# A change to a kernel

A Trainium2 kernel in raw Bass. Each change is traced through the code before it is run; then its result is given, and at the end why.

## The inputs

From the reference program:

~~~python
D_MODEL = 1024
BATCH = 1
SEQ = 512
DEPTH = 1
HEAD_DIM = 64
RWKV_WIDTH = D_MODEL // 2
RWKV_HEADS = RWKV_WIDTH // HEAD_DIM
DECAY_LORA = 64
ICLR_LORA = 64
RWKV_GN_EPS = 64e-5
NSA_WIDTH = D_MODEL // 4
NSA_HEADS = NSA_WIDTH // HEAD_DIM
N_BRANCH = 3
CMP_BLOCK = 32
CMP_STRIDE = 16
SEL_BLOCK = 64
SEL_TOPK = 16
WINDOW = 512
MEM_LEN = 256
MEM_WIDTH = D_MODEL // 4
MEM_HEADS = 4
MEM_HEAD_DIM = MEM_WIDTH // MEM_HEADS
MIX_WIDTH = RWKV_WIDTH + NSA_WIDTH + MEM_WIDTH
ROPE_THETA = 500000.0
ROPE_DIM = HEAD_DIM // 4
Q_BLOCK = 128
NORM_EPS = 1e-6
NEG_INF = -1e30
FORCE_SCORE = 1e4
RWKV_SIZES = (RWKV_WIDTH, RWKV_WIDTH, RWKV_WIDTH, RWKV_WIDTH, DECAY_LORA, ICLR_LORA)
NSA_SIZES = (NSA_WIDTH, NSA_WIDTH, NSA_HEADS * N_BRANCH) + (HEAD_DIM,) * 6
MEM_SIZES = (MEM_WIDTH, MEM_WIDTH)
RWKV_COLS = sum(RWKV_SIZES)
NSA_COLS = sum(NSA_SIZES)
MEM_COLS = sum(MEM_SIZES)
IN_COLS = RWKV_COLS + NSA_COLS + MEM_COLS
DEPTH_2 = 2
CHUNK = 64
QBLOCK = 128
EPS = 1e-6
SB_DH = 64
def setup_inputs(seed=0):
    out = dict(first_inputs(seed))
    for name, value in second_inputs(seed + 1).items():
        if name != "x":
            out[name + "_2"] = value
    return out
def setup_inputs(seed=0):
    import zlib
    import numpy as np
    out = dict(_drawn_inputs(seed))
    spreads = {}
    factors = {'rwkv_w_up': 8.0,
     'rwkv_k_k': 3.803,
     'rwkv_ln_w': 3.191,
     'rwkv_ln_b': 6.769,
     'nsa_gate_b': 4.463,
     'nsa_out_g': 2.962,
     'mem_out_g': 2.835,
     'ev_norm_2': 3.02,
     'diff_lq1_2': 8.0,
     'diff_subln_2': 5.265,
     'mla_g_cq_2': 8.0,
     'mla_g_ckv_2': 8.0,
     'od_norm_2': 6.231,
     'xa_norm_2': 8.0,
     'xa_mem_norm_2': 8.0,
     'final_norm_2': 2.845}
    for name, (base, spread) in spreads.items():
        noise = np.random.default_rng([zlib.crc32(name.encode()), seed]).standard_normal(out[name].shape)
        drawn = base * np.exp(spread * noise) if base else spread * noise
        out[name] = jnp.asarray(drawn.astype(out[name].dtype))
    for name, factor in factors.items():
        out[name] = (out[name] * factor).astype(out[name].dtype)
    return out
~~~

## The kernel

This version passes the check below. Parts that the changes do not touch are left out, as marked.

~~~python
from contextlib import ExitStack
from itertools import zip_longest
import concourse.bass as bass
from concourse import mybir
F32 = mybir.dt.float32
F32R = mybir.dt.float32r
ALU = mybir.AluOpType
ACT = mybir.ActivationFunctionType
AX = mybir.AxisListType.X
P = 128
T = 512
ND = 8
# ... lines 13 to 22 left out
CCOLS = [("ident", 128), ("ones", 128), ("blk", 128), ("ntri", 128), ("nones", 128), ("causal", 128),
# ... lines 24 to 31 left out
COFF, CN = offsets(CCOLS)
class Counts:
    def __init__(self, sems, banks):
        self.sems, self.banks = sems, banks
        self.at, self.release = {}, {}
# ... lines 37 to 44 left out
    def tell(self, eng, *key, frees=None):
        self.n[eng] += 1
        self.at[eng, key] = self.n[eng]
        if frees is not None:
            self.release[frees] = (eng, key)
        return self.sems[eng], 1
    def also(self, eng, *key):
        self.at[eng, key] = self.n[eng]
    def done(self, eng, *key):
        return self.sems[eng], 0 if self.counting else self.at[eng, key]
    def own(self, eng):
        return self.sems[eng], self.n[eng]
# ... lines 57 to 74 left out
    def bank(self, *key):
        return self.banks[self.where[key]]
    def unit(self, name, u):
# ... lines 78 to 105 left out
    return ap.unsqueeze(1).to_broadcast([128, n, ap.shape[1]])
def mm(pe, out, lhsT, rhs, start, stop):
    return pe.matmul(out, lhsT, rhs, start=start, stop=stop, skip_group_check=True)
def tr(pe, M, out, in_):
    n = in_.shape[0]
    return pe.transpose(out, in_, M.C("ident")[0:n, 0:n])
def round_unit(K, M, a, u):
    a.wait_ge(*K.landed(f"raw{u % 4}", u // 4 + 1))
    if u >= 3:
        a.wait_ge(*K.done("pe", "unit", u - 3))
    a.activation(M.wr[u % 3][:, 0:1024], M.raw[u % 4], ACT.Copy).then_inc(*K.tell("act", "hi", u))
# ... lines 117 to 129 left out
def dense(K, M, pe, key, name, unit, hi, lo, nk=8, m=(0, 128), n=T, wk=0, fresh=None, same=None, last=True):
# ... lines 131 to 143 left out
        done = mm(pe, out, w_lo, hi[k], False, k == nk - 1)
# ... lines 145 to 148 left out
def split_hi(K, M, a, name, i, src, hi, gcol, width=T):
    a.activation(hi, src, ACT.Copy, scale=gcol).then_inc(*K.tell("act", *name, "hi", i))
# ... lines 151 to 154 left out
def square(K, a, name, i, src, acc, tmp, scale=1.0):
# ... lines 156 to 163 left out
def stats_tensor(K, M, pe, name, acc, n=T, last=7, ones="ones"):
# ... lines 165 to 174 left out
    K.table = "log"
def rsqrt(K, a, name, dst, src, scale, bias, frees):
    log_table(K, a)
    a.activation(dst, src, ACT.Ln, bias=bias, scale=scale).then_inc(*K.tell("act", *name, "ln", frees=frees))
    a.wait_ge(*K.own("act"))
    a.activation(dst, dst, ACT.Exp, scale=-0.5).then_inc(*K.tell("act", *name, "R"))
def stats_scalar(K, M, a, name, R, d, n=T):
    a.wait_ge(*K.done("pe", *name, "ss"))
    rsqrt(K, a, name, R, K.bank(*name, "ss")[:, 0:n], 1.0 / d, M.PV("eps6"), (*name, "ss"))
def tanh(K, a, out, in_, scale=1.0, bias=0.0):
    K.table = "exp"
    return a.activation(out, in_, ACT.Tanh, scale=scale, bias=bias)
def evac(K, M, v, key, dst, R, m=128, scale=None):
    v.wait_ge(*K.done("pe", *key))
    v.wait_ge(*K.own("dve"))
    if scale is not None:
        v.scalar_tensor_tensor(out=dst, in0=K.bank(*key)[0:m, 0:dst.shape[1]], scalar=scale, in1=R, op0=ALU.mult,
                               op1=ALU.mult).then_inc(*K.tell("dve", *key, frees=key))
        return
    v.tensor_tensor(dst, K.bank(*key)[0:m, 0:dst.shape[1]], R, ALU.mult).then_inc(
        *K.tell("dve", *key, frees=key))
def turn_tensor(K, M, pe, key, src, m=128):
# ... lines 197 to 200 left out
        done = tr(pe, M, b[:, j * m:j * m + m], src[0:m, j * 128:j * 128 + 128])
    done.then_inc(*K.tell("pe", *key, "t"))
def turn_scalar(K, a, key, dst, m=128):
    a.wait_ge(*K.done("pe", *key, "t"))
    a.activation(dst, K.bank(*key, "t")[:, 0:4 * m], ACT.Copy).then_inc(
        *K.tell("act", *key, "t", frees=(*key, "t")))
class Item:
# ... lines 208 to 216 stand in the diff
        if len(self.heads) * nk <= T:
            return tiles[n % 2][0][:, hh * nk:hh * nk + nk]
        return tiles[n % 2][hh][:, 0:nk]
    def banks(self, n):
        return [self.heads] if len(self.heads) * self.items[n].nk <= T else [[hh] for hh in self.heads]
def head_tensor(K, M, pe, h):
    end = len(h.items)
    for step in range(end + 2):
# ... lines 225 to 239 left out
        if n >= 0:
# ... lines 241 to 248 left out
            cs = slice(item.i * 128, item.i * 128 + 128)
            for j in range(item.nk // 128):
                for hh in h.heads:
                    pt = h.place(h.pt, n, hh)
# ... lines 253 to 258 left out
        if 0 <= n < end:
            nk = h.items[n].nk
            pe.wait_ge(*K.done("dve", *h.key, "pr", n))
            for g, group in enumerate(h.banks(n)):
                b = K.take(*h.key, "t", n, g)
                pe.wait_ge(*K.clear(*h.key, "t", n, g))
                for z, hh in enumerate(group):
                    pr = h.place(h.pr, n, hh)
                    for j in range(0, nk, 128):
# ... lines 268 to 273 stand in the diff
        n = step - 1
        if 0 <= n < end:
            item, st = h.items[n], h.st[n % 2]
# ... lines 277 to 283 left out
            for hh in h.heads:
                pr = h.place(h.pr, n, hh)
                v.tensor_scalar(pr, pr, st[:, 6 + hh:7 + hh], None, ALU.mult).then_inc(
                    *K.tell("dve", *h.key, "pr", n))
        n = step
        if n < end:
# ... lines 290 to 306 stand in the diff
    for step in range(end + 2):
        n = step
        if n < end:
            nk, st = h.items[n].nk, h.st[n % 2]
            a.wait_ge(*K.done("dve", *h.key, "nmax", n))
            if n >= 2:
# ... lines 313 to 319 stand in the diff
            nk = h.items[n].nk
            if n >= 2:
                a.wait_ge(*K.done("pe", *h.key, "pv", n - 2))
            for g, group in enumerate(h.banks(n)):
                a.wait_ge(*K.done("pe", *h.key, "t", n, g))
                dst = h.pt[n % 2][0][:, 0:len(group) * nk] if len(group) > 1 else h.place(h.pt, n, group[0])
                a.activation(dst, K.bank(*h.key, "t", n, g)[:, 0:len(group) * nk], ACT.Copy).then_inc(
                    *K.tell("act", *h.key, "pt", n, frees=(*h.key, "t", n, g)))
        yield
def silu_scalar(K, a, key, src, tmp):
    a.wait_ge(*K.done("dve", *key))
    tanh(K, a, tmp, src, scale=0.5).then_inc(*K.tell("act", *key, "th"))
# ... lines 332 to 352 left out
def memory_split_scalar(K, M, a, name, mem, gname, hi, acc, tmp, which=range(ND)):
# ... lines 354 to 357 left out
def memory_split_vector(K, M, v, name, mem, gname, hi, lo, acc, tmp, which=range(ND)):
# ... lines 359 to 361 left out
def memory_tensor(K, M, pe, name, wname, n, hi, lo, acc, tmp):
    first = True
    for a in range(0, n, 2):
        for u in (a, a + 1):
# ... lines 366 to 368 left out
            first = False
# ... lines 370 to 393 left out
def memory_scalar(K, M, a, name, n, vap, R):
    first = True
    for a0 in range(0, n, 2):
        for u in (a0, a0 + 1):
# ... lines 398 to 400 left out
            first = False
            yield
        for u in (a0, a0 + 1):
# ... lines 404 to 406 left out
            a.wait_ge(*K.done("pe", *name, "vt", u))
            a.activation(vap(0, u), b[:, 0:128], ACT.Copy).then_inc(*K.tell("act", *name, "vt0", u))
            a.activation(vap(1, u), b[:, 128:256], ACT.Copy).then_inc(
                *K.tell("act", *name, "vt", u, frees=(*name, "vt", u)))
N0, M0 = ("n", 0), ("m", 0)
def start_tensor(K, M, pe):
    pe.wait_ge(*K.landed("cst", 2))
    b = K.take("lam")
    pe.wait_ge(*K.done("dve", "lqk"))
    mm(pe, b[:, 0:2], M.C("ones")[0:64, :], M.ls[0:64, 0:2], True, True).then_inc(*K.tell("pe", "lam"))
def start_vector(K, M, v):
    g = M.first
    v.wait_ge(*K.landed("cst", 2))
# ... lines 420 to 427 left out
    v.tensor_scalar(M.omm, M.PV("mu", 0, 17), -1.0, 1.0, ALU.mult, ALU.add).then_inc(*K.tell("dve", "omm"))
# ... lines 429 to 432 left out
def start_scalar(K, M, a):
    g = M.first
    a.wait_ge(*K.landed("cst", 2))
    for i in range(ND):
        a.wait_ge(*K.landed(f"x{i}", 1))
        split_hi(K, M, a, N0, i, M.X[i], M.hi[0][i], M.PV("norm_in_g", i))
        if i == 1:
            round_unit(K, M, a, 0)
        square(K, a, N0, i, M.X[i], g.x_acc, g.x_tmp)
    round_unit(K, M, a, 1)
def first_memory_tensor(K, M, pe):
    g = M.first
    yield
    yield
    yield from memory_tensor(K, M, pe, M0, "w_mem_kv", 2, g.mem_hi, g.mem_lo, g.mem_acc, g.mem_vtmp)
def first_memory_vector(K, M, v):
    g = M.first
# ... lines 450 to 487 left out
def half(x):
    return slice(x * 64, x * 64 + 64)
def masks_vector(K, M, v):
    v.wait_ge(*K.landed("rm", 3))
    for tile in M.lm2:
        masks = r3(tile, 4)
        v.tensor_copy(masks[64:128, :, 0:64], masks[64:128, :, 64:128]).then_inc(*K.tell("dve", "masks"))
    v.wait_ge(*K.own("dve"))
    for q in range(2):
        v.tensor_copy(M.first.eye[half(q), :], M.C("ident")[half(q), half(q)]).then_inc(*K.tell("dve", "eye"))
QUARTERS = [(c, h, q) for c in range(4) for h in range(2) for q in range(2)]
def inverse_tensor(K, M, pe, k, L):
    for c in range(4):
        for h in range(2):
# ... lines 502 to 517 left out
        done = mm(pe, K.bank(*k, "ti", h)[half(q), c * 64:c * 64 + 64], L.KR(c, 0)[half(h), half(q)],
                  L.a[half(h), at:at + 64], c == 0, True)
# ... lines 520 to 555 left out
        done = mm(pe, K.bank(*k, "th", h)[half(h), at:at + 64], L.Xt[half(h), at:at + 64],
                  L.Z[half(h), q * 256 + c * 64:q * 256 + c * 64 + 64], c == 0 and q == 0, True)
# ... lines 558 to 572 left out
        done = tr(pe, M, b[:, c * 128:c * 128 + 128], L.TH[:, c * 128:c * 128 + 128])
# ... lines 574 to 696 left out
        cs = slice(c * 128, c * 128 + 128)
# ... lines 698 to 749 left out
    k, sh, st = ("rw", i), M.first, L.st
# ... lines 751 to 772 left out
        cs = slice(c * 128, c * 128 + 128)
# ... lines 774 to 801 left out
    for half, base in enumerate((L.kr0, L.kr1)):
# ... lines 803 to 854 left out
def rwkv_scalar(K, M, a, i, L):
    k, st = ("rw", i), L.st
# ... lines 857 to 862 left out
    for name, x, bias in (("w", L.sg, M.w0h), ("a", L.a, M.a0h)):
# ... lines 864 to 870 left out
    a.activation(L.Sx, L.Sx, ACT.Exp, scale=-DECAY_C).then_inc(*K.tell("act", *k, "Ex"))
    a.activation(L.sg, L.S, ACT.Exp, scale=DECAY_C).then_inc(*K.tell("act", *k, "E2"))
    a.wait_ge(*K.own("act"))
    a.activation(L.S, L.S, ACT.Exp, scale=-DECAY_C).then_inc(*K.tell("act", *k, "E"))
# ... lines 875 to 878 left out
    a.activation(L.tmp, L.tmp, ACT.Exp, scale=-0.5).then_inc(*K.tell("act", *k, "kn"))
# ... lines 880 to 884 left out
    for name, dst, scale in (("vt", L.vt, 1.0), ("kt", L.kt, 1.0), ("bt", L.bt, -1.0)):
# ... lines 886 to 890 left out
    for c in range(4):
        cs = slice(c * 128, c * 128 + 128)
# ... lines 893 to 916 left out
def rope_vector(K, v, key, src, dst, cos, sin, tmp, made=None):
# ... lines 918 to 926 left out
def nsa_tensor(K, M, pe):
# ... lines 928 to 942 left out
    before = None
    for key, u, src in (("q0", 17, s.q[0]), ("q1", 18, s.q[1]), ("ks", 24, s.ks), ("kw", 25, s.kw), ("vsw", 26, s.tmp2)):
# ... lines 945 to 952 left out
        before = (key,), "rot_n", src, K.done("dve", key)
# ... lines 954 to 963 left out
    for h in range(4):
        hp = slice((h % 2) * 64, (h % 2) * 64 + 64)
# ... lines 966 to 973 left out
def nsa_vector(K, M, v):
    s, R = M.nsa, M.first.R
# ... lines 976 to 979 left out
    for half in range(2):
# ... lines 981 to 992 left out
    before = None
    for key, src, dst in (("q0", s.q[0], s.qr[0]), ("q1", s.q[1], s.qr[1]), ("ks", s.ks, s.ks), ("kw", s.kw, s.kw),
# ... lines 995 to 1004 left out
        before = (key,), src, dst
        weight_lo(K, M, v)
# ... lines 1007 to 1012 stand in the diff
    v.wait_ge(*K.done("act", "gl", "t"))
    for tt in range(4):
        v.tensor_tensor(gl3[:, tt, :], gl3[:, tt, :], M.PV("gate_b", 0, 12), ALU.add).then_inc(
            *K.tell("dve", "gl", "bias"))
# ... lines 1017 to 1021 left out
    v.wait_ge(*K.landed("cmask", 1))
    v.wait_ge(*K.done("pe", "cs"))
    for h in range(4):
        v.tensor_tensor(cp3[:, h * 4:h * 4 + 4, :], bv[h % 2][:, h * 4:h * 4 + 4, :], cma, ALU.add).then_inc(
# ... lines 1026 to 1053 left out
def nsa_scalar(K, M, a):
# ... lines 1055 to 1060 left out
    for key in ("q0", "q1", "ks", "kw", "vsw"):
# ... lines 1062 to 1072 left out
    a.wait_ge(*K.done("dve", "cs", "sub"))
    a.activation(cp3, cp3, ACT.Exp, scale=0.125).then_inc(*K.tell("act", "cs", "e"))
    yield
    yield
def nsa_heads(M, z):
# ... lines 1078 to 1081 left out
    items = []
    for br, k in enumerate((s.ks, s.kw)):
        for i in range(4):
            items.append(Item(i, i * 128 + 128,
                              [[(s.qr[z][hp, i * 128:i * 128 + 128], k[hp, 0:i * 128 + 128])] for hp in rows],
# ... lines 1087 to 1093 stand in the diff
    K.take("nsao", z, bank=6)
    pe.wait_ge(*K.done("dve", "cp"))
    for hh in range(2):
# ... lines 1097 to 1105 left out
    for hh in range(2):
# ... lines 1107 to 1130 left out
    for hh in range(2):
# ... lines 1132 to 1145 left out
def mem_heads(M, z):
    s = M.memh
    rows = [slice(0, 64), slice(64, 128)]
# ... lines 1149 to 1155 stand in the diff
    yield
    K.take("memo", z, bank=7)
# ... lines 1158 to 1161 left out
    block_norm_tensor(K, M, pe, ("memy", z), s.pr[1][0])
    yield
    yield
# ... lines 1165 to 1171 stand in the diff
    v.tensor_copy(y, K.bank("memo", z)).then_inc(*K.tell("dve", "memo", z, frees=("memo", z)))
    weight_lo(K, M, v)
    evac(K, M, v, ("mgt", z), s.q, M.first.R)
# ... lines 1175 to 1196 left out
def first_layer(rwkv, nsa, heads, memory, mem, then=()):
# ... lines 1198 to 1210 left out
class Next:
    def __init__(self, name, gname, hi, lo):
        self.name, self.gname, self.hi, self.lo = name, gname, hi, lo
def residual_tensor(K, M, pe, key, wname, u0, hi, lo, fresh=None):
    for u in range(ND):
        dense(K, M, pe, (*key, u), wname, u0 + u, hi, lo, fresh=fresh if u == 0 else None)
def residual_vector(K, M, v, key, nxt=None, squares=None):
# ... lines 1218 to 1226 left out
def residual_scalar(K, M, a, key, nxt=None, squares=None):
# ... lines 1228 to 1266 left out
def factors_scalar(K, M, a):
# ... lines 1268 to 1270 left out
    a.activation(g.t, g.t, ACT.Ln, bias=M.PV("eps6"), scale=1.0 / 1024).then_inc(*K.tell("act", *EV, "ln"))
    a.wait_ge(*K.own("act"))
    a.activation(g.t, g.t, ACT.Exp, scale=-0.5).then_inc(*K.tell("act", *EV, "r"))
# ... lines 1274 to 1284 stand in the diff
        dense(K, M, pe, (*k, n), "ev_w_in", u, hi, lo)
# ... lines 1286 to 1289 left out
    for step in range(6):
        i = step
        if i < 4:
            nk = (i + 1) * 128
# ... lines 1294 to 1312 left out
        if 0 <= i < 4:
            b = K.take(*k, "t", i)
            pe.wait_ge(*K.clear(*k, "t", i))
            pe.wait_ge(*K.done("dve", *k, "pr", i))
# ... lines 1317 to 1323 left out
    mm(pe, b, M.C("ones"), L.sq, True, True).then_inc(*K.tell("pe", *k, "ss"))
    yield
# ... lines 1326 to 1335 stand in the diff
        i = step - 1
        if 0 <= i < 4:
            nk, st, pr = (i + 1) * 128, L.st[i % 2], L.pr[i % 2]
# ... lines 1339 to 1342 left out
            v.tensor_scalar(pr[:, 0:nk], pr[:, 0:nk], st[:, 4:5], None, ALU.mult).then_inc(
                *K.tell("dve", *k, "p1", i))
            v.wait_ge(*K.own("dve"))
            v.scalar_tensor_tensor(out=pr[:, 0:nk], in0=L.pr2[:, 0:nk], scalar=st[:, 5:6], in1=pr[:, 0:nk],
                                   op0=ALU.mult, op1=ALU.add).then_inc(*K.tell("dve", *k, "pr", i))
        i = step
        if i < 4:
# ... lines 1350 to 1364 stand in the diff
        yield
    yield
    v.wait_ge(*K.done("act", *k, "ss", "R"))
    v.scalar_tensor_tensor(out=M.Y[h], in0=M.Y[h], scalar=M.ls[:, 5:6], in1=L.sq, op0=ALU.mult,
                           op1=ALU.mult).then_inc(*K.tell("dve", "Y", 1, h))
    yield
def diff_scalar(K, M, a, h, L):
# ... lines 1372 to 1376 left out
    for step in range(6):
        i = step
        if i < 4:
            nk, st = (i + 1) * 128, L.st[i % 2]
            if i >= 1:
                a.wait_ge(*K.done("dve", *k, "pr", i - 1))
            a.wait_ge(*K.done("dve", *k, "nmax", i))
            if i >= 2:
# ... lines 1385 to 1391 stand in the diff
            nk = (i + 1) * 128
# ... lines 1393 to 1395 left out
            a.activation(L.pt[i % 2][:, 0:nk], K.bank(*k, "t", i)[:, 0:nk], ACT.Copy).then_inc(
                *K.tell("act", *k, "pt", i, frees=(*k, "t", i)))
        if step == 5:
            a.wait_ge(*K.done("dve", *k, "o"))
            a.activation(L.sq, M.Y[h], ACT.Square).then_inc(*K.tell("act", *k, "sq"))
# ... lines 1401 to 1407 left out
    stats_tensor(K, M, pe, name, M.acc, last=n - 1)
def mla_tensor(K, M, pe):
# ... lines 1410 to 1418 left out
    stats_tensor(K, M, pe, MQ, M.acc, last=1)
# ... lines 1420 to 1422 left out
    stats_tensor(K, M, pe, MK, M.acc, last=0)
# ... lines 1424 to 1426 left out
    unit = None
    for m in range(6):
        if m == 0:
            pe.wait_ge(*K.done("dve", *MQ, "lo", 1))
        unit = dense(K, M, pe, ("uq", m), "uq", m // 4, q_hi, q_lo, nk=2, wk=m % 4 * 2,
# ... lines 1432 to 1436 left out
    unit = None
    for h in range(4):
        if h == 0:
            pe.wait_ge(*K.done("dve", *MK, "lo", 0))
        unit = dense(K, M, pe, ("ukn", h), "ukv", 0, k_hi, k_lo, nk=1, wk=h, same=unit, last=False)
# ... lines 1442 to 1444 left out
        pe.wait_ge(*K.clear("ukv", h, "t"))
        pe.wait_ge(*K.done("act", "ukv", h))
        for j in range(4):
            done = tr(pe, M, b[:, j * 128:j * 128 + 128], s.pr[h % 2][:, j * 128:j * 128 + 128])
        done.then_inc(*K.tell("pe", "ukv", h, "t"))
        yield
def low_vector(K, M, v, name, n, gname, c, hi, lo):
    v.wait_ge(*K.done("act", *name, "R"))
    for i in range(n):
        v.scalar_tensor_tensor(out=c[i], in0=c[i], scalar=M.PV(gname, i), in1=M.even.R, op0=ALU.mult,
                               op1=ALU.mult).then_inc(*K.tell("dve", *name, "c", i))
    for i in range(n):
        v.wait_ge(*K.done("act", *name, "hi", i))
# ... lines 1458 to 1463 stand in the diff
    rope_vector(K, v, ("kr",), s.kr, s.kr, s.cos, s.sin, s.pr[0])
    yield
    for n, u in enumerate((12, 13)):
        project(K, M, v, ("low", u), s.kn[n])
# ... lines 1468 to 1494 left out
def mla_scalar(K, M, a):
# ... lines 1496 to 1513 left out
    for m in range(6):
# ... lines 1515 to 1517 left out
        dst = M.Y[4 + m] if m < 4 else s.qrp[m - 4]
# ... lines 1519 to 1522 left out
    for h in range(4):
# ... lines 1524 to 1528 left out
        a.activation(s.kn[h], K.bank("ukn", h), ACT.Copy).then_inc(*K.tell("act", "ukn", h, frees=("ukn", h)))
        a.wait_ge(*K.done("pe", "ukv", h))
        a.activation(s.pr[h % 2], K.bank("ukv", h), ACT.Copy).then_inc(*K.tell("act", "ukv", h, frees=("ukv", h)))
        yield
        a.wait_ge(*K.done("pe", "ukv", h, "t"))
        a.activation(s.vn[h], K.bank("ukv", h, "t"), ACT.Copy).then_inc(
            *K.tell("act", "ukv", h, "t", frees=("ukv", h, "t")))
        yield
def mla_head(M, h, L):
    s = M.even
    hp = slice((h % 2) * 64, (h % 2) * 64 + 64)
    v3 = r3(s.vn[h], 4)
    items = [Item(i, i * 128 + 128,
                  [[(M.Y[4 + h][:, i * 128:i * 128 + 128], s.kn[h][:, 0:i * 128 + 128]),
# ... lines 1543 to 1549 stand in the diff
def mla_head_vector(K, M, v, h, L):
    yield from head_vector(K, M, v, mla_head(M, h, L))
def mla_head_scalar(K, M, a, h, L):
    for n, _ in enumerate(head_scalar(K, M, a, mla_head(M, h, L))):
        if n == 5:
            a.wait_ge(*K.done("pe", "ml", h, "pv", 3))
            a.activation(M.Y[4 + h], K.bank("mlo", h), ACT.Copy).then_inc(*K.tell("act", "Y", 1, 4 + h, frees=("mlo", h)))
        yield
def even_layer(M, mla, head, diff):
    A, B, C = M.even.lanes
# ... lines 1560 to 1563 left out
        yield
def cross_head(M, n, h, L):
# ... lines 1566 to 1572 stand in the diff
        dense(K, M, pe, ("xq", n, h, z), f"wq{n}", 2 * h + z, M.hi[r], M.lo[r], fresh=fresh if z == 0 else None)
        if fresh is not None and z == 0:
            stats_tensor(K, M, pe, fresh, M.acc)
def queries_vector(K, M, v, n, h, fresh=None):
    for z in range(2):
# ... lines 1578 to 1584 stand in the diff
        if fresh is not None and z == 0:
            stats_scalar(K, M, a, fresh, M.R, 1024)
# ... lines 1587 to 1632 left out
def cross_layer(M, keys, head):
    A, B = M.cross.lanes
# ... lines 1635 to 1644 left out
def mlp_vector(K, M, v, n, r, nxt, squares=None):
# ... lines 1646 to 1660 left out
def mlp_scalar(K, M, a, n, r, nxt, squares=None):
# ... lines 1662 to 1680 left out
def sb_tensor(K, M, pe, z, L, r):
# ... lines 1682 to 1692 left out
    for j in (3, 2, 1, 0):
        q0, n = j * 128, T - j * 128
        for hh in range(2):
            hp = slice(hh * 64, hh * 64 + 64)
            b = K.take(*k, "s", j, hh)
# ... lines 1698 to 1704 stand in the diff
    pe.wait_ge(*K.clear(*k, "o"))
    pe.wait_ge(*K.done("act", *k, "v", "t"))
    pe.wait_ge(*K.done("act", *k, "aw", 0, 1))
    for j in range(4):
        for hh in range(2):
# ... lines 1710 to 1713 left out
def sb_sums_tensor(K, M, pe, z, L):
# ... lines 1715 to 1717 left out
    for j in (3, 2, 1, 0):
        n = T - j * 128
# ... lines 1720 to 1726 stand in the diff
                mm(pe, b[:, at:n], M.nones, sb_parts(L.hi, hh, i), False, False)
                mm(pe, b[:, at:n], M.nones, sb_parts(L.lo, hh, i), False, False)
            mm(pe, b[:, 0:n], M.ntri, sb_parts(L.hi, hh, j), False, False)
            mm(pe, b[:, 0:n], M.ntri, sb_parts(L.lo, hh, j), False, True).then_inc(*K.tell("pe", *k, "c", j, hh))
        yield
    yield
def sb_vector(K, M, v, z, L):
# ... lines 1734 to 1737 left out
    evac(K, M, v, (*k, "q"), L.q, M.R, scale=0.125)
    yield
    for n, dst in (("k", L.k), ("v", L.w[3])):
        weight_lo(K, M, v)
# ... lines 1742 to 1751 stand in the diff
def sb_softplus_vector(K, M, v, z, L):
# ... lines 1753 to 1755 left out
    for j in (3, 2, 1, 0):
        n = T - j * 128
        for hh in range(2):
            v.wait_ge(*K.done("act", *k, "ln", j, hh))
            v.scalar_tensor_tensor(out=sb_parts(L.hi, hh, j), in0=K.bank(*k, "s", j, hh)[:, 0:n], scalar=0.0,
                                   in1=sb_parts(L.w, hh, j), op0=ALU.max, op1=ALU.add).then_inc(
                *K.tell("dve", *k, "hi", j, hh))
        for hh in range(2):
# ... lines 1764 to 1767 left out
        for hh in range(2):
            v.wait_ge(*K.done("dve", *k, "rest", j, hh))
            v.tensor_tensor(sb_parts(L.lo, hh, j), sb_parts(L.rest, hh, j), sb_parts(L.w, hh, j),
                            ALU.add).then_inc(*K.tell("dve", *k, "lo", j, hh))
# ... lines 1772 to 1774 left out
def sb_scalar(K, M, a, z, L):
    k = ("sb", z)
# ... lines 1777 to 1783 stand in the diff
    weight_hi(K, M, a)
    yield
    turn_scalar(K, a, (*k, "v"), L.v)
    for j in (3, 2, 1, 0):
# ... lines 1788 to 1794 stand in the diff
            log_table(K, a)
            a.wait_ge(*K.own("act"))
            a.activation(sp, sp, ACT.Ln, bias=M.PV("one")).then_inc(*K.tell("act", *k, "ln", j, hh))
# ... lines 1798 to 1807 left out
        for hh in range(2):
# ... lines 1809 to 1815 left out
def sb_layer(M, main, behind):
    A, B, C = M.sb.lanes
# ... lines 1818 to 1896 left out
def load(K, s, name, dst, src):
    s.dma_start(dst, src).then_inc(*K.sent(name))
def sync_program(K, M, s, dram):
    load(K, s, "cst", M.pv, dram["pvec"])
    for n, (name, u) in enumerate(K.units):
# ... lines 1902 to 1924 left out
        if (name, u) == ("w_out", 2):
            s.wait_ge(*K.done("pe", "rw", 1, "var"))
            for i in range(ND):
                load(K, s, f"x{i}", M.X[i], dram["xT"][i])
        if (name, u) == ("w_out", 5):
            s.wait_ge(*K.done("dve", "r0", 0))
# ... lines 1931 to 1937 stand in the diff
            s.wait_ge(*K.done("dve", "r1" if name == "ev_w_out" else "r4", 0))
            for i in range(ND):
                load(K, s, f"mem{i}", M.cross.mem[i], dram["mem2T"][i])
# ... lines 1941 to 1947 left out
def build(nc, dram):
    with ExitStack() as ctx:
        def sb(name, cols, dt=F32):
            return ctx.enter_context(nc.sbuf_tensor(name, [P, cols], dt))[:, :]
        M = Memory()
        cst_at = fence_address(nc.sbuf_base)
        M.cst, M.pv, omm, st = sb("cst", CN), sb("pv", PN), sb("omm", 40), [sb(f"st{i}", 66) for i in range(16)]
        M.raw = [sb(f"raw{i}", 1024) for i in range(4)]
        M.wr = [sb(f"wr{i}", 2048, F32R) for i in range(3)]
        at = fence_address(nc.sbuf_base)
        sb("tiles", (TILES + 32) * T + 16)
        def tile(name, n, dt=F32):
            return nc.alloc_sbuf_tensor_at(name, [P, T], dt, offset=at + n * T * 4)[:, :]
# ... lines 1961 to 1966 left out
        M.C = lambda name: M.cst[:, COFF[name][0]:COFF[name][0] + COFF[name][1]]
        M.PV = lambda name, i=0, n=1: M.pv[:, POFF[name][0] + i:POFF[name][0] + i + n]
        M.omm, M.w0h, M.a0h, M.ls = omm[:, 0:17], omm[:, 17:21], omm[:, 21:25], omm[:, 25:31]
        M.two = omm[:, 31:39]
        M.X, M.Y = tiles("X", 0, 8), tiles("Y", 8, 8)
        M.hi = [[tile(f"hi{r}_{i}", plain(r, i), F32R) for i in range(ND)] for r in range(2)]
        M.lo = [[tile(f"lo{r}_{i}", plain(r, 8 + i), F32R) for i in range(ND)] for r in range(2)]
        M.mem_hi, M.mem_lo = [halves(x[0:4]) for x in M.hi], [halves(x[0:4]) for x in M.lo]
        M.R, M.acc, M.sq = tile("R", 16), tile("acc", 17), tiles("sq", 18, 2)
        M.by_dve = [(0, i) for i in range(8)] + [(1, i) for i in range(4)]
        g = M.first = Memory()
        g.R, g.m512, M.lm2, g.lora, g.wdad = M.R, tile("m512", 17), tiles("lm", 18, 2), tile("lora", 20), tile("wdad", 21)
        g.lm = lambda l: M.lm2[l // 4][:, l % 4 * 128:l % 4 * 128 + 64]
        g.eye = M.lm2[0][:, 64:128]
# ... lines 1981 to 1990 left out
        def pair_tiles(name, n, g_at, xf, s4, y, stats, after=None):
# ... lines 1992 to 2005 left out
        A = [pair_tiles(f"ra{i}_", [*range(22, 32), 33, 35], 32, 33, range(0, 8), i, st[0]) for i in range(2)]
        late = ("rw", 3, "pg")
        B = pair_tiles("rb_", [plain(1, 8 + i) for i in range(8)] + [36, 37, 42, 38], 39, 20,
                       [plain(0, i) for i in range(8)], 2, st[1], late)
        C = pair_tiles("rc_", [plain(1, i) for i in range(8)] + [40, 41, 43, 44], 45, 42,
                       [plain(0, 8 + i) for i in range(8)], 3, st[12], late)
        M.rwkv, M.before = [*A, B, C], [None, 0, None, None]
# ... lines 2013 to 2018 stand in the diff
        s.tmp, s.tmp2 = tile("nsa_tmp", plain(1, 14)), tile("nsa_tmp2", plain(1, 15))
        s.kexp = nc.alloc_sbuf_tensor_at("nsa_kexp", [P, 2 * T], F32, offset=at + plain(1, 2) * T * 4)[:, :]
        s.sq, s.pr = s.tmp2, [tiles("nsa_pra", 38, 2), tiles("nsa_prb", 40, 2)]
        s.pt = [tiles("nsa_pta", 42, 2), [tile("nsa_ptb0", plain(1, 0)), tile("nsa_ptb1", plain(1, 1))]]
        s.h, s.kc, s.vc, s.gl, s.sc, s.st = st[2:4], st[4], st[5], st[6], st[7], st[8:10]
        s = M.memh = Memory()
        s.q, s.st = tile("mem_q", plain(1, 9)), st[10:12]
        s.pr, s.pt = [[x] for x in tiles("mem_pr", plain(1, 10), 2)], [[x] for x in tiles("mem_pt", plain(1, 12), 2)]
        s = M.between = Memory()
        s.R, s.t, s.acc, s.sq = tile("r", 31), tile("rt", 30), tile("facc", 32), tiles("fsq", 33, 2)
# ... lines 2029 to 2035 stand in the diff
        A, B, C = s.lanes = Memory(), Memory(), Memory()
        A.pr, A.pt, A.st, A.bank = s.pr, [s.cos, s.sin], st[0:2], 5
        for L, name, at_, bank in ((B, "db_", list(range(39, 46)) + [plain(0, 3)], 6),
                                   (C, "dc_", [plain(0, i) for i in (4, 5, 6, 7, 11, 12, 13, 14)], 7)):
            L.q, L.k, L.v, L.pr2 = (tile(name + n, at_[i]) for i, n in enumerate(("q", "k", "v", "p2")))
            L.pr, L.pt = [[tile(f"{name}{n}{i}", at_[j + i]) for i in range(2)] for n, j in (("pr", 4), ("pt", 6))]
# ... lines 2042 to 2044 left out
        s.mem, s.acc, s.sq = halves(tiles("mem", 20, 4)), tile("macc", 32)[:, 0:256], [t[:, 0:256] for t in tiles("msq", 33, 2)]
        kt, vt = tiles("kt", 24, 4), tiles("vt", 28, 4)
        s.kap = lambda u: kt[u // 2][:, u % 2 * 256:u % 2 * 256 + 256]
        s.vap = lambda mt, u: vt[mt * 2 + u // 4][:, u % 4 * 128:u % 4 * 128 + 128]
        s.vtmp, s.R = tiles("mv", 35, 2), tile("mR", 37)[:, 0:256]
        s.lanes = Memory(), Memory()
        for i, L in enumerate(s.lanes):
            L.pr, L.pt = tiles(f"x{i}_pr", 38 + 4 * i, 2), tiles(f"x{i}_pt", 40 + 4 * i, 2)
            L.st, L.banks = st[2 * i:2 * i + 2], (4 + 2 * i, 5 + 2 * i)
        M.mlp_tmp = tiles("mlp", 20, 4)
        s = M.sb = Memory()
        s.lanes = Memory(), Memory(), Memory()
        for L, name, at_ in zip(s.lanes, ("sa_", "sb_", "sc_"), (
                [*range(20, 32), 44, 45, 18, 19], [*range(32, 44), *(plain(0, i) for i in range(12, 16))],
                [*(plain(0, i) for i in range(12)), 17, 13, 14, 15])):
            L.q, L.k, L.v, L.w = tile(name + "q", at_[0]), tile(name + "k", at_[1]), tile(name + "v", at_[2]), [
                tile(f"{name}w{i}", at_[3 + i]) for i in range(5)]
# ... lines 2062 to 2069 stand in the diff
        for counting in (True, False):
            K.begin(counting)
# ... lines 2072 to 2078 left out
def _constants():
# ... lines 2080 to 2096 left out
    def tables(half, base):
        inv = f(base) ** (-np.arange(half, dtype=f) / f(half))
        ang = np.arange(T, dtype=f)[None, :] * inv.astype(f)[:, None]
        cos, sin = np.ones((128, T), f), np.zeros((128, T), f)
# ... lines 2101 to 2107 left out
    strict, incl = (a < b).astype(f), (a <= b).astype(f)
# ... lines 2109 to 2130 left out
def _layout(x):
# ... lines 2132 to 2162 left out
    ukv = x["mla_w_ukv_2"][0].reshape(128, 4, 2, 128).transpose(0, 2, 1, 3)
# ... lines 2164 to 2193 left out
def kernel(**inputs):
# ... lines 2195 to 2199 left out
    dram = {}
    for name, a in arrays.items():
        dram[name] = nc.dram_tensor("d_" + name, a.shape, mybir.dt.from_np(a.dtype), kind="ExternalInput").ap()
    dram["outT"] = nc.dram_tensor("d_outT", (8, 128, T), F32, kind="ExternalOutput").ap()
# ... lines 2204 to 2207 left out
~~~

## The check

Each version is built for the chip and then run in the instruction-level simulator with its race detector on. The run must end, and the outputs must be finite and agree with the reference within bounds. A version can fail by a data race, a semaphore race, a deadlock, NaN or inf, wrong values, a read of memory that it has not written, or a refusal by the build. The simulator fills memory that was never written with NaN and refuses most reads of bytes that still belong to an earlier tile.

## Change 1, to the kernel above

~~~diff
--- before.py
+++ after.py
@@ -208,9 +208,9 @@
     def __init__(self, i, nk, prods, outs, gate=None):
         self.i, self.nk, self.prods, self.outs, self.gate = i, nk, prods, outs, gate
 class Heads:
-    def __init__(self, key, items, scale, ready, values, pr, pt, st, diag=None, first=True):
+    def __init__(self, key, items, scale, ready, values, pr, pt, st, mask=None, first=True):
         self.key, self.items, self.scale, self.ready, self.values = key, items, scale, ready, values
-        self.pr, self.pt, self.st, self.diag, self.first = pr, pt, st, diag, first
+        self.pr, self.pt, self.st, self.mask, self.first = pr, pt, st, mask, first
         self.heads = range(len(items[0].prods))
     def place(self, tiles, n, hh):
         nk = self.items[n].nk
@@ -268,6 +268,9 @@
                         done = tr(pe, M, b[:, z * nk + j:z * nk + j + 128], pr[:, j:j + 128])
                 done.then_inc(*K.tell("pe", *h.key, "t", n, g))
         yield
+def masked_max(K, v, b, mask, scale, nmax, *key):
+    v.tensor_tensor_reduce(out=b, in0=b, in1=mask, scale=-scale, scalar=3e38, op0=ALU.add, op1=ALU.min,
+                           accum_out=nmax).then_inc(*K.tell("dve", *key))
 def head_vector(K, M, v, h):
     w, end = len(h.heads), len(h.items)
     for step in range(end + 2):
@@ -290,17 +293,11 @@
             nk, st = h.items[n].nk, h.st[n % 2]
             v.wait_ge(*K.done("pe", *h.key, "s", n))
             for hh in h.heads:
-                b = K.bank(*h.key, "s", n, hh)
-                if h.diag is not None:
-                    v.tensor_tensor(b[:, nk - 128:nk], b[:, nk - 128:nk], h.diag, ALU.add).then_inc(
-                        *K.tell("dve", *h.key, "diag", n, hh))
-            v.wait_ge(*K.own("dve"))
-            for hh in h.heads:
-                v.tensor_reduce(st[:, hh:hh + 1], K.bank(*h.key, "s", n, hh)[:, 0:nk], AX, ALU.max).then_inc(
-                    *K.tell("dve", *h.key, "max", n, hh))
-            v.wait_ge(*K.own("dve"))
-            v.tensor_scalar(st[:, 2:2 + w], st[:, 0:w], -h.scale, None, ALU.mult).then_inc(
-                *K.tell("dve", *h.key, "nmax", n))
+                b, nmax = K.bank(*h.key, "s", n, hh)[:, 0:nk], st[:, 2 + hh:3 + hh]
+                if h.mask is not None:
+                    masked_max(K, v, b, h.mask[:, T - nk:T], h.scale, nmax, *h.key, "nmax", n)
+                else:
+                    v.tensor_reduce(nmax, b, AX, ALU.max, negate=True).then_inc(*K.tell("dve", *h.key, "nmax", n))
         yield
 def head_scalar(K, M, a, h):
     end = len(h.items)
@@ -313,7 +310,7 @@
                 a.wait_ge(*K.done("pe", *h.key, "t", n - 2, len(h.banks(n - 2)) - 1))
             for hh in h.heads:
                 a.activation(h.place(h.pr, n, hh), K.bank(*h.key, "s", n, hh)[:, 0:nk], ACT.Exp,
-                             bias=st[:, 2 + hh:3 + hh], scale=h.scale, accum_out=st[:, 4 + hh:5 + hh]).then_inc(
+                             bias=st[:, 2 + hh:3 + hh], scale=1.0 if h.mask is None else -1.0, accum_out=st[:, 4 + hh:5 + hh]).then_inc(
                     *K.tell("act", *h.key, "e", n, hh, frees=(*h.key, "s", n, hh)))
         n = step - 1
         if 0 <= n < end:
@@ -1007,6 +1004,8 @@
         evac(K, M, v, (key,), src, R)
         yield
     weight_lo(K, M, v)
+    v.memset(s.mask[:, 0:384], 0.0).then_inc(*K.tell("dve", "mask0"))
+    v.tensor_copy(s.mask[:, 384:T], M.C("causal")).then_inc(*K.tell("dve", "mask"))
     evac(K, M, v, ("gl",), s.tmp[0:12, :], R[0:12, :], 12)
     yield
     gl3 = s.gl[:, 0:48].rearrange("p (t c) -> p t c", t=4)
@@ -1087,7 +1086,7 @@
                               [[(("nsao", z), hp.start, lambda j, br=br: vs3[:, j, br * 64:br * 64 + 64])]
                                for hp in rows], gl5[:, i, 2 * z:2 * z + 2, 1 + br]))
     return Heads(("nsa", z), items, 0.125, [("dve", "kw", "rope")], [("act", "vsw", "t")], s.pr, s.pt, s.st,
-                 diag=M.C("causal"), first=False)
+                 mask=s.mask, first=False)
 def nsa_heads_tensor(K, M, pe, z):
     s = M.nsa
     cp3 = s.cp.rearrange("p (g c) -> p g c", g=16)[:, :, 0:31]
@@ -1149,7 +1148,7 @@
     items = [Item(i, 256, [[(s.q[hp, i * 128:i * 128 + 128], M.first.kap(z)[hp, :])] for hp in rows],
                   [[(("memo", z), hp.start, lambda j, hp=hp: M.first.vap(j, z)[:, hp])] for hp in rows])
              for i in range(4)]
-    return Heads(("memh", z), items, 0.125, [("dve", "mq", z)], [("act", *M0, "vt", 1)], s.pr, s.pt, s.st)
+    return Heads(("memh", z), items, 1.0, [("dve", "mq", z)], [("act", *M0, "vt", 1)], s.pr, s.pt, s.st)
 def mem_heads_tensor(K, M, pe, z):
     s = M.memh
     dense(K, M, pe, ("mq", z), "w_in", 21 + z, M.hi[0], M.lo[0])
@@ -1165,7 +1164,7 @@
 def mem_heads_vector(K, M, v, z):
     s, y = M.memh, M.Y[6 + z]
     weight_lo(K, M, v)
-    evac(K, M, v, ("mq", z), s.q, M.first.R)
+    evac(K, M, v, ("mq", z), s.q, M.first.R, scale=0.125)
     yield
     yield from head_vector(K, M, v, mem_heads(M, z))
     v.wait_ge(*K.done("pe", "memo", z))
@@ -1274,11 +1273,11 @@
 def scale_vector(K, M, v, name, gname, i, R):
     v.scalar_tensor_tensor(out=M.X[i], in0=M.X[i], scalar=M.PV(gname, i), in1=R, op0=ALU.mult,
                            op1=ALU.mult).then_inc(*K.tell("dve", *name, "x", i))
-def project(K, M, v, key, dst):
+def project(K, M, v, key, dst, scale=None):
     weight_lo(K, M, v)
     if key == ("kr",):
         factors_vector(K, M, v)
-    evac(K, M, v, key, dst, M.R)
+    evac(K, M, v, key, dst, M.R, scale=scale)
 def diff_tensor(K, M, pe, h, L):
     k, hi, lo = ("df", h), M.hi[1], M.lo[1]
     for n, u in (("q", h), ("k", 4 + h), ("v", 8 + h)):
@@ -1326,10 +1325,10 @@
     yield
 def diff_vector(K, M, v, h, L):
     k = ("df", h)
-    for n, dst in (("q", L.q), ("k", L.k), ("v", L.sq)):
-        project(K, M, v, (*k, n), dst)
-        yield
     slope = 2.0 ** (-8.0 * (h + 1) / 4)
+    for n, dst, scale in (("q", L.q, 0.125 / slope), ("k", L.k, None), ("v", L.sq, None)):
+        project(K, M, v, (*k, n), dst, scale)
+        yield
     if h < 2:
         v.wait_ge(*K.landed("cs", 4))
     for step in range(6):
@@ -1350,15 +1349,7 @@
             nk, st = (i + 1) * 128, L.st[i % 2]
             v.wait_ge(*K.done("pe", *k, "s", i, 1))
             for z in range(2):
-                b = K.bank(*k, "s", i, z)
-                v.scalar_tensor_tensor(out=b[:, 0:nk], in0=M.even.dist(i), scalar=slope * 8.0, in1=b[:, 0:nk],
-                                       op0=ALU.mult, op1=ALU.add).then_inc(*K.tell("dve", *k, "bias", i, z))
-            v.wait_ge(*K.own("dve"))
-            for z in range(2):
-                v.tensor_reduce(st[:, z:z + 1], K.bank(*k, "s", i, z)[:, 0:nk], AX, ALU.max).then_inc(
-                    *K.tell("dve", *k, "max", i, z))
-            v.wait_ge(*K.own("dve"))
-            v.tensor_scalar(st[:, 6:8], st[:, 0:2], -0.125, None, ALU.mult).then_inc(*K.tell("dve", *k, "nmax", i))
+                masked_max(K, v, K.bank(*k, "s", i, z)[:, 0:nk], M.even.dist(i), slope, st[:, 6 + z:7 + z], *k, "nmax", i)
         if step == 5:
             v.wait_ge(*K.done("pe", *k, "pv", 3))
             v.tensor_copy(M.Y[h], K.bank(*k, "o")).then_inc(*K.tell("dve", *k, "o", frees=(*k, "o")))
@@ -1385,7 +1376,7 @@
                 a.wait_ge(*K.done("pe", *k, "t", i - 2))
             for z, pr in enumerate((L.pr[i % 2], L.pr2)):
                 a.activation(pr[:, 0:nk], K.bank(*k, "s", i, z)[:, 0:nk], ACT.Exp, bias=st[:, 6 + z:7 + z],
-                             scale=0.125, accum_out=st[:, 2 + z:3 + z]).then_inc(
+                             scale=-1.0, accum_out=st[:, 2 + z:3 + z]).then_inc(
                     *K.tell("act", *k, "e", i, z, frees=(*k, "s", i, z)))
         i = step - 1
         if 0 <= i < 4:
@@ -1458,6 +1449,7 @@
         v.tensor_tensor(lo[i], c[i], hi[i].bitcast(F32), ALU.subtract).then_inc(*K.tell("dve", *name, "lo", i))
 def mla_vector(K, M, v):
     s = M.even
+    v.memset(s.cm[:, 0:384], 0.0).then_inc(*K.tell("dve", "cm0"))
     project(K, M, v, ("kr",), s.kr)
     yield
     v.wait_ge(*K.landed("mcs", 2))
@@ -1543,7 +1535,7 @@
                     (s.qrp[h // 2][hp, i * 128:i * 128 + 128], s.kr[hp, 0:i * 128 + 128])]],
                   [[(("mlo", h), 0, lambda j: v3[:, j, :])]]) for i in range(4)]
     return Heads(("ml", h), items, 192.0 ** -0.5, [("act", "ukn", h), ("dve", "qrp", h // 2, "rope")],
-                 [("act", "ukv", h, "t")], [[x] for x in L.pr], [[x] for x in L.pt], L.st, diag=s.cm)
+                 [("act", "ukv", h, "t")], [[x] for x in L.pr], [[x] for x in L.pt], L.st, mask=s.cm)
 def mla_head_tensor(K, M, pe, h, L):
     K.take("mlo", h, bank=L.bank)
     yield from head_tensor(K, M, pe, mla_head(M, h, L))
@@ -1566,7 +1558,7 @@
     s = M.cross
     items = [Item(i, 256, [[(M.Y[2 * h + z][:, i * 128:i * 128 + 128], s.kap(2 * h + z)) for z in range(2)]],
                   [[(("xo", n, h, z), 0, lambda j, z=z: s.vap(j, 2 * h + z)) for z in range(2)]]) for i in range(4)]
-    return Heads(("xh", n, h), items, 1.0 / 16, [("dve", "xq", n, h, 1), ("dve", "m", n + 1, "k", 2 * h + 1)],
+    return Heads(("xh", n, h), items, 1.0, [("dve", "xq", n, h, 1), ("dve", "m", n + 1, "k", 2 * h + 1)],
                  [("act", "m", n + 1, "vt", 2 * h + 1)], [[x] for x in L.pr], [[x] for x in L.pt], L.st)
 def queries_tensor(K, M, pe, n, h, r, fresh=None):
     for z in range(2):
@@ -1578,7 +1570,7 @@
         weight_lo(K, M, v)
         if fresh is not None and z == 0:
             v.wait_ge(*K.done("act", *fresh, "R"))
-        evac(K, M, v, ("xq", n, h, z), M.Y[2 * h + z], M.R)
+        evac(K, M, v, ("xq", n, h, z), M.Y[2 * h + z], M.R, scale=1.0 / 16)
 def queries_scalar(K, M, a, n, h, fresh=None):
     for z in range(2):
         weight_hi(K, M, a)
@@ -1698,7 +1690,11 @@
             pe.wait_ge(*K.clear(*k, "s", j, hh))
             if j == 3 and hh == 0:
                 pe.wait_ge(*K.done("dve", *k, "k"))
-            mm(pe, b[:, 0:n], L.k[hp, q0:q0 + 128], L.q[hp, q0:T], True, False).then_inc(*K.tell("pe", *k, "s", j, hh))
+            mm(pe, b[:, 0:n], L.k[hp, q0:q0 + 128], L.q[hp, q0:T], True, False)
+        pe.wait_ge(*K.done("act", "rounded"))
+        for hh in range(2):
+            mm(pe, K.bank(*k, "s", j, hh)[:, 0:128], M.unit, M.strict, False, False).then_inc(
+                *K.tell("pe", *k, "s", j, hh))
         yield
         yield
     b = K.take(*k, "o")
@@ -1720,7 +1716,6 @@
         yield
         for hh in range(2):
             b = K.bank(*k, "s", j, hh)
-            pe.wait_ge(*K.done("act", "tri"))
             pe.wait_ge(*K.done("dve", *k, "lo", j, hh))
             for i in range(3, j, -1):
                 at = (i - j) * 128
@@ -1742,10 +1737,6 @@
         evac(K, M, v, (*k, n), dst, M.R)
         yield
     for j in (3, 2, 1, 0):
-        for hh in range(2):
-            b = K.bank(*k, "s", j, hh)
-            v.wait_ge(*K.done("pe", *k, "s", j, hh))
-            v.tensor_tensor(b[:, 0:128], b[:, 0:128], M.C("sbm"), ALU.add).then_inc(*K.tell("dve", *k, "mask", j, hh))
         yield
         yield
     yield
@@ -1777,7 +1768,8 @@
     weight_hi(K, M, a)
     if z == 0:
         stats_scalar(K, M, a, OD, M.R, 1024)
-        a.activation(M.tri, M.cst[:, COFF["ntri"][0]:COFF["ntri"][0] + 256], ACT.Copy).then_inc(*K.tell("act", "tri"))
+        for name, rounded in (("ident", M.unit), ("ntri", M.ntri), ("nones", M.nones), ("sbm", M.strict)):
+            a.activation(rounded, M.C(name), ACT.Copy).then_inc(*K.tell("act", "rounded"))
     yield
     weight_hi(K, M, a)
     yield
@@ -1788,7 +1780,7 @@
         n = T - j * 128
         for hh in range(2):
             sp = sb_parts(L.w, hh, j)
-            a.wait_ge(*K.done("dve", *k, "mask", j, hh))
+            a.wait_ge(*K.done("pe", *k, "s", j, hh))
             a.activation(sp, K.bank(*k, "s", j, hh)[:, 0:n], ACT.Abs).then_inc(*K.tell("act", *k, "abs", j, hh))
             a.wait_ge(*K.own("act"))
             a.activation(sp, sp, ACT.Exp, scale=-1.0).then_inc(*K.tell("act", *k, "en", j, hh))
@@ -1931,7 +1923,7 @@
             for j in range(3):
                 w = min(T, 1280 - j * T)
                 load(K, s, "cs", M.even.dist_t[j][:, 0:w], dram["dist"][:, j * T:j * T + w])
-            load(K, s, "cs", M.even.cm, dram["cmask"])
+            load(K, s, "cs", M.even.cm[:, 384:T], dram["cmask"])
             load(K, s, "mcs", M.even.cos, dram["mla_cos"])
             load(K, s, "mcs", M.even.sin, dram["mla_sin"])
         if (name, u) in (("ev_w_out", 4), ("sb_w_out", 4)):
@@ -2013,6 +2005,7 @@
         s = M.nsa = Memory()
         s.cos, s.sin, s.w1, s.w2, s.cm = (tile("nsa_cos", 36), tile("nsa_sin", 37), tiles("cmp_w1", 38, 4),
                                           tile("cmp_w2", 42), tile("cmp_mask", 43))
+        s.mask = s.cos
         s.q, s.qr = tiles("nsa_q", plain(1, 0), 2), tiles("nsa_qr", plain(1, 2), 2)
         s.kcv, s.ks, s.kw, s.vsw, s.cp = (tile("nsa_" + n, plain(1, 4 + i)) for i, n in enumerate(
             ("kcv", "ks", "kw", "vsw", "cp")))
@@ -2029,7 +2022,7 @@
         s = M.even = Memory()
         d = s.dist_t = tiles("dist", 20, 3)
         s.dist = lambda i: (d[0][:, 0:128], d[2][:, 0:256], d[0][:, 128:512], d[1])[i]
-        s.cm = tile("cmask", 23)[:, 0:128]
+        s.cm = tile("cmask", 23)
         s.cos, s.sin, s.kr, s.kn, s.vn = (tile("mla_cos", 24), tile("mla_sin", 25), tile("mla_kr", 26),
                                           tiles("mla_kn", 27, 4), tiles("mla_vn", 31, 4))
         s.qrp, s.pr, s.R = tiles("mla_qr", 35, 2), tiles("mla_pr", 37, 2), s.kn[3]
@@ -2062,8 +2055,9 @@
             L.hi, L.lo = ([tile(f"{name}{half}{i}", at_[n], F32R) for i, n in enumerate(which)] for half, which in (
                 ("hi", (8, 9, 10, 0, 1)), ("lo", (11, 12, 13, 14, 15))))
             L.rest = [tile(f"{name}rest{i}", at_[11 + i]) for i in range(5)]
-        tri = nc.alloc_sbuf_tensor_at("tri", [P, 256], F32R, offset=cst_at + COFF["ntri"][0] * 4)[:, :]
-        M.tri, M.ntri, M.nones = tri, tri[:, 0:128], tri[:, 128:256]
+        M.unit, M.ntri, M.nones, M.strict = (
+            nc.alloc_sbuf_tensor_at("rounded_" + n, [P, 128], F32R, offset=cst_at + COFF[n][0] * 4)[:, :]
+            for n in ("ident", "ntri", "nones", "sbm"))
         banks = [ctx.enter_context(nc.psum_tensor(f"ps{i}", [P, 512], F32))[:, :] for i in range(8)]
         sems = {n: ctx.enter_context(nc.semaphore("s_" + n)) for n in ["pe", "dve", "act"] + LOADS}
         K = Counts(sems, banks)
~~~

### Trace

1. Hunks in order.
- `Heads`: `diag` renamed `mask`.
- New `masked_max`: one `tensor_tensor_reduce`, PSUM bank in place, `accum_out=nmax`.
- `head_vector`: diag, max and nmax with two `K.own` waits become one instruction per head, writing `st[:, 2+hh]`.
- `head_scalar`: Exp scale becomes ±1.
- `nsa_vector`: memset and copy into `s.mask`.
- `nsa_heads` and `mla_head`: `mask=`.
- `mem_heads` and `cross_head`: scale 1.0, with 0.125 and 1/16 moved into `evac`.
- `project`: passes `scale`.
- `diff_vector` and `diff_scalar`: q scaled by `0.125 / slope`, `masked_max` into `st[:, 6+z]`, Exp scale −1.
- `mla_vector`: memset of `s.cm[:, 0:384]`.
- `sb_tensor`: mask matmul with `M.unit`, `M.strict`.
- `sb_sums_tensor`: "tri" wait removed.
- `sb_vector`: mask add and its PE wait removed.
- `sb_scalar`: four rounding copies; Abs waits on PE.
- `sync_program`: cmask goes to `cm[:, 384:T]`.
- `build`: `s.mask = s.cos` (tile 36), `cm` is all of tile 23, four `rounded_` aliases over `cst`.

2. Arithmetic. This reads the operand names as out = (in0 op0 in1)·scale, reduced with op1 from `scalar`; the Trainium skill does not say what the instruction computes. Then b = −scale·(s+mask), the minimum is −scale·max, and Exp(−b + nmax) = exp(scale·(s+mask−max)), as before. For diff, q' = q·0.125/slope and slope·(s·0.125/slope + dist) = 0.125·s + slope·dist, which equals the old 0.125·(s + 8·slope·dist). Slopes for h=0..3 are 1/4, 1/16, 1/64, 1/256, so the factors 0.5, 2, 8, 32 are exact. Without a mask the query is pre-scaled and `negate=True` gives −max. `evac(..., scale=)` has its own branch with the same tell key. The values agree.

3. Mask slices. `h.mask[:, T - nk:T]`: nk=128 gives 384:512 (causal only), nk=256 gives 256:512 (128 zeros, then causal), nk=512 gives 0:512. The causal block falls on the last 128 keys each time. The operands are one PSUM input, one SBUF input and an fp32 PSUM output, all from partition 0, which VectorE allows.

4. Key ("nmax", n) is now told once per head. `tell` overwrites `self.at`, so `K.done` returns the count of the last head, which covers both. PE is ordered by `v.wait_ge(*K.done("pe", *h.key, "s", n))`. The bank passes DVE → ACT through "nmax" and is freed by "e".

5. Can `st[:, 2+hh]` be overwritten while Exp n−2 reads it as bias? In step n, DVE first scales pr(n−1) by `st[:, 6+hh]`, which derives from the sums of Exp n−1; the waits stand in lines 277 to 283, left out. The removed waits were DVE-own only and never ordered ACT. For diff, `st[:, 6:8]` of parity i is read by Exp i−2 on ACT, and the same holds. The removed own-waits could have covered other same-engine hazards. Columns 6+hh of the other parity are rewritten at the next step behind left-out lines. `tensor_scalar(pr...)` read parity n−1 at step n and that parity is rewritten at step n+2, with no printed own-wait between. The deciding lines are not printed, and a reciprocal feeding a pointer scalar needs a wait at step n+1.

6. `s.mask` aliases `nsa_cos`. The readers of cos are the `rope_vector` calls on DVE. The loop carries `before = (key,), src, dst`, so ropes run one trip late: kw's rope runs in the trip of the fifth key, vsw by the tensor and scalar lists. Each trip ends in `evac(K, M, v, (key,), src, R)`, which holds `v.wait_ge(*K.own("dve"))` before its instruction. That wait covers every rope instruction issued earlier in the trip. The memset follows the loop and `weight_lo`. Is a rope pending after the loop? The printed lines after it are `weight_lo`, the gl evac and the bias, so none appears there. Programs run interleaved by `yield`, and tile 36 also belongs to pair B (`[36, 37, 42, 38]`), but nsa already held it as cos. The mask lengthens that tenure through the nsa heads; pair B's timing (`late = ("rw", 3, "pg")`) is left out. The nsa tiles share `plain(1, ·)` and 38, 42 with B, so B cannot overlap the nsa heads on them. The next `evac(gl)` own-wait completes both mask writes before any `masked_max`. The name is the same tensor, so no stale-tile read arises.

7. `s.cm`, tile 23. Columns 384:512 are loaded by DMA under "cs"; the count of "cs" loads stays 4. Columns 0:384 are set by `v.memset` as the first line of `mla_vector`, with no wait in front. The two ranges are disjoint. Who held tile 23 before? Pair A, `[*range(22, 32), 33, 35]`, in the first layer. The old DMA wrote columns 0:128 of this tile behind `s.wait_ge(*K.done("dve", "r0", 0))`, a DVE event of the residual after the first layer. The memset sits later in the DVE stream, after residual work that waited on PE's output projection, which follows all rwkv outputs. Between the layers, cross tiles `mem` (20–23, halves) and `mlp_tmp` (20–23) cover tile 23, but cm and dist are loaded at ("w_out", 5) into 20–23 and must survive, so those users come after the even layer; their load waits on "r1". `between` uses 30–34. The write is ordered. `evac` for "kr" own-waits before any reader. The DMA part is read by `masked_max` in mla heads, as `h.diag` was, after `landed("cs", 4)` in `diff_vector` or earlier lines, unchanged.

8. In-place rounding of `ident`. `M.unit` covers the bytes of `M.C("ident")` under a new tensor name. `tr` still reads `M.C("ident")[0:n, 0:n]`. After the z=0 copy in `sb_scalar`, transposes follow: `turn_scalar(K, a, (*k, "v"), L.v)` waits on ("v","t"), produced by `turn_tensor` through `tr`. That transpose reads "cst" bytes last written under "rounded_ident". The simulator refuses most reads of bytes that belong to another tile. For ntri and nones the passing code never read `cst` there again, so it is no precedent. Ordering is a second question. The copy runs in ACT's first segment for z=0. The transpose of v waits on DVE's evac of v, which stands on DVE behind a `weight_lo` that waits on a later `weight_hi` call on ACT; that tell counts after "rounded", so the write precedes the read. Earlier transposes precede the OD stats that `stats_scalar` waits on. The race closes; the ownership does not. The bytes hold the rounded tile's data and are read as `cst`. Whether the build also objects to an fp32 read is not stated in the Trainium skill. Both tensors are live aliases, `rounded_ident` made by `alloc_sbuf_tensor_at` over `cst`, and the rule as stated names an "earlier tile": `rounded_ident` is the earlier writer for this read.

9. The sb mask matmul. The score matmul has start=True in its own bank; the second, with start False, adds identᵀ·sbm on columns 0:128, where the bits are set. Matmuls complete in program order per the Trainium skill, "PSUM — Partial Sum Buffer". `K.done("act", "rounded")` is the fourth copy and covers ntri and nones for the later sums, which sit behind the softplus chain. That chain reads the bank on DVE after ("ln", j, hh), which follows PE's tell. The removed DVE wait guarded the removed add. The shorter matmuls over 0:128 are float32r on both sides.

10. Weighing. The arithmetic, counts and mask slices close. Step 8 leaves the one printed concern: `cst` ident bytes rewritten under another name and read again by `tr`, on every schedule. Against it, the kernel aliases across names elsewhere (`L.rest` F32 over `L.lo` F32R, read by `tensor_tensor` only after writing under its own name), which gives no example of a cross-name read passing. A build refusal of `tensor_tensor_reduce` or `negate` is possible but not shown. The forecast is a refused read at the first sb transpose of v.

Verdict before the run: it reads memory that it has not written, or goes out of bounds (chance of passing: 36 in 100).

### Result

The version read memory that it had not written, or went out of bounds.

~~~text
RuntimeError: Attempt to read data for sbuf tensor cst (id: 6) accessed memory that's potentially conflicting with
  - rounded_ident_420 (line 2059, 
~~~

## Trying a fix

Step 8 found it: `rounded_ident_420`, the line 2059 alias filled by `sb_scalar`, owns bytes that `tr` reads as `cst` (id 6). The message is cut after the line number. The mask product needs unrounded fp32 operands, so `ident` and `sbm` can both stay in `cst`.

~~~diff
--- before.py
+++ after.py
@@ -1694,5 +1694,5 @@
         pe.wait_ge(*K.done("act", "rounded"))
         for hh in range(2):
-            mm(pe, K.bank(*k, "s", j, hh)[:, 0:128], M.unit, M.strict, False, False).then_inc(
+            mm(pe, K.bank(*k, "s", j, hh)[:, 0:128], M.C("ident"), M.C("sbm"), False, False).then_inc(
                 *K.tell("pe", *k, "s", j, hh))
         yield
@@ -1769,5 +1769,5 @@
     if z == 0:
         stats_scalar(K, M, a, OD, M.R, 1024)
-        for name, rounded in (("ident", M.unit), ("ntri", M.ntri), ("nones", M.nones), ("sbm", M.strict)):
+        for name, rounded in (("ntri", M.ntri), ("nones", M.nones)):
             a.activation(rounded, M.C(name), ACT.Copy).then_inc(*K.tell("act", "rounded"))
     yield
@@ -2056,7 +2056,7 @@
                 ("hi", (8, 9, 10, 0, 1)), ("lo", (11, 12, 13, 14, 15))))
             L.rest = [tile(f"{name}rest{i}", at_[11 + i]) for i in range(5)]
-        M.unit, M.ntri, M.nones, M.strict = (
+        M.ntri, M.nones = (
             nc.alloc_sbuf_tensor_at("rounded_" + n, [P, 128], F32R, offset=cst_at + COFF[n][0] * 4)[:, :]
-            for n in ("ident", "ntri", "nones", "sbm"))
+            for n in ("ntri", "nones"))
         banks = [ctx.enter_context(nc.psum_tensor(f"ps{i}", [P, 512], F32))[:, :] for i in range(8)]
         sems = {n: ctx.enter_context(nc.semaphore("s_" + n)) for n in ["pe", "dve", "act"] + LOADS}
~~~

Nothing rewrites `ident` or `sbm` any more, so the transposes and the mask product read `cst` as loaded. An fp32 matmul on `cst` already stands in `start_tensor`, and the product still adds onto set bits in the score bank. The kept wait on `rounded` now counts two copies and covers `ntri` and `nones`. No space is added. The risk is a fault later in the program that the refusal hid, such as a race around the stick-breaking banks. Chance of passing: 77 in 100.

The patched version passed the check.

The run confirms that giving up the `ident` and `sbm` aliases removes the refused read; it was not made on a chip. This cures the fault. "The mask product needs unrounded fp32 operands" is too strong: it can take them, and the printed lines show no rule against float32r. The float32r form is given up. The cut message names no reading instruction; that it is `tr` follows from the printed code, not from the message. No printed line reads `sbm` as `cst` after its copy, so dropping that alias was not shown necessary.

## Why change 1 failed

The deciding rule is the check's, borne out by the message: most reads of bytes last written under another tensor are refused, even between two live aliases. Before the change only `ntri` and `nones` were rounded in place, and their printed readers, the sums matmuls, used the rounded names. An identity holds only 0 and 1, which a rounding copy should keep, so likely only the checker objects; not run on a chip.

The trace in hindsight. Step 8 decided it. The result settles two doubts: the ownership rule does apply between two live aliases, and the build accepted `tensor_tensor_reduce` and `negate`. The patched version keeps the lines of steps 2 to 7 and, from step 9, the mask matmul in fp32 instead of float32r, with its wait; "rounded" now counts two copies, and that wait serves the later sums. The simulator accepts that arithmetic and ordering. Steps 5, 6 and 7 rested on left-out lines, step 2 on a guessed meaning of the instruction, and the ordering argument and choice of first reader in step 8 on the unprinted `weight_hi` and `weight_lo` and the partly unprinted `turn_tensor`.

To carry over. When a change lays a new tensor over the bytes of an existing one and writes through the new name, list every later reader of those bytes, shared helpers such as `tr` included, and check that each reads under the name that wrote last.
